# A change to a kernel

A Trainium2 kernel in raw Bass. Each change is traced through the code before it is run; then its result is given, and at the end why.

## The inputs

From the reference program:

~~~python
D_MODEL = 1024
BATCH = 1
SEQ = 512
DEPTH = 2
GRID_W = 64
CTX_LEN = 256
EPS = 1e-6
POOL_WINDOWS = (2, 4, 8, 16)
POOL_GROUPS = len(POOL_WINDOWS)
POOL_GROUP_DIM = D_MODEL // 8
POOL_WIDTH = POOL_GROUPS * POOL_GROUP_DIM
SGU_HEADS = 4
SGU_HEAD_DIM = D_MODEL // 8
SGU_WIDTH = SGU_HEADS * SGU_HEAD_DIM
CHUNK = 128
AB_IN = 2 * POOL_WIDTH + 3 * SGU_WIDTH
AB_MIX = POOL_WIDTH + SGU_WIDTH
FNET_HEADS = 4
FNET_HEAD_DIM = D_MODEL // 8
FNET_WIDTH = FNET_HEADS * FNET_HEAD_DIM
MLA_HEADS = 8
QK_NOPE = 64
QK_ROPE = 32
V_DIM = 64
Q_LORA = D_MODEL // 4
KV_LORA = D_MODEL // 8
MLA_WIDTH = MLA_HEADS * V_DIM
CD_IN = 2 * FNET_WIDTH + Q_LORA + KV_LORA + QK_ROPE + MLA_WIDTH
CD_MIX = FNET_WIDTH + MLA_WIDTH
ROPE_AXIS = QK_ROPE // 2
ROPE_BASE = 10000.0
Q_BLOCK = 128
ALPHA = (2 * DEPTH) ** 0.25
BETA = (8 * DEPTH) ** -0.25
N_EVEN = (DEPTH + 1) // 2
N_ODD = DEPTH // 2
DEPTH_2 = 1
MEM_LEN = 256
NEG_INF = -1e30
CONV_WIDTH = 512
CONV_KERNEL = 31
NSA_HEADS = 8
def setup_inputs(seed=0):
    out = dict(first_inputs(seed))
    for name, value in second_inputs(seed + 1).items():
        if name != "x":
            out[name + "_2"] = value
    return out
def setup_inputs(seed=0):
    import zlib
    import numpy as np
    out = dict(_drawn_inputs(seed))
    spreads = {}
    factors = {'ctx': 8.0,
     'c_ctx': 8.0,
     'ab_b_mod': 8.0,
     'ab_pool_scale': 8.0,
     'ab_sgu_b': 8.0,
     'ab_ln_b': 5.016,
     'cd_b_mod': 8.0,
     'cd_q_norm': 8.0,
     'cd_kv_norm': 8.0,
     'cd_w_q_up': 8.0,
     'cd_w_kv_up': 4.739,
     'cd_ln_b': 4.885,
     'mix_norm_g_2': 6.101,
     'conv_dw_b_2': 3.562,
     'conv_ln_g_2': 6.211,
     'conv_ln_b_2': 7.481,
     'cmp_pos_2': 8.0,
     'cmp_b1_2': 8.0,
     'cmp_b2_2': 8.0,
     'mem_q_norm_g_2': 8.0,
     'mem_kv_norm_g_2': 8.0,
     'peer_norm_g_2': 8.0,
     'peer_w_q_2': 4.14,
     'peer_sub_keys_2': 4.157,
     'peer_u_2': 4.603,
     'peer_v_2': 4.144,
     'final_norm_g_2': 2.823}
    for name, (base, spread) in spreads.items():
        noise = np.random.default_rng([zlib.crc32(name.encode()), seed]).standard_normal(out[name].shape)
        drawn = base * np.exp(spread * noise) if base else spread * noise
        out[name] = __import__('jax').numpy.asarray(drawn.astype(out[name].dtype))
    for name, factor in factors.items():
        out[name] = (out[name] * factor).astype(out[name].dtype)
    return out
~~~

## The kernel

This version passes the check below. Parts that the changes do not touch are left out, as marked.

~~~python
import numpy as np
import concourse.bass as bass
from concourse import mybir
from contextlib import ExitStack
D, L, LC, P = 1024, 512, 256, 128
T = L + LC
KC = D // P
EPS = 1e-6
ALPHA = 4 ** 0.25
NEG = -1e30
SEGS = [(0, L), (L, LC)]
POOL_WINDOWS = (2, 4, 8, 16)
POOL_W = 8 + 512 + 8 + 256
POOL_AT = (8, 528)
HEADS, QK, DV = 8, 96, 64
N_CMP = 31
TAPS = 31
RING = 3
# ... lines 19 to 31 left out
N_BLOCKS = sum(n for _, n in BLOCKS)
FIRST_OF_TWO = sum(n for _, n in BLOCKS[:[name for name, _ in BLOCKS].index("cd_out")])
BLOCK_SLOT = [b if b < 4 else (b - 1) % RING if b < FIRST_OF_TWO else (b - FIRST_OF_TWO + 1) % 2 for b in range(N_BLOCKS)]
N_RING = N_BLOCKS - 4
# ... lines 36 to 45 left out
TILE_FIRST = [min(n for n in range(ITEMS) if ITEM_TILE[n] == t) for t in range(4)]
# ... lines 47 to 50 left out
    out, done = {}, 0
# ... lines 52 to 69 left out
class Jobs:
    def __init__(self):
        self.uses = [0] * 8
        self.next = 0
    def take(self, bank):
        self.uses[bank] += 1
        return bank, self.uses[bank]
    def turn(self, n, avoid=()):
        out = []
        for _ in range(n):
            while self.next in avoid:
                self.next = (self.next + 1) % 8
            out.append(self.take(self.next))
            self.next = (self.next + 1) % 8
        return out
    def align(self):
        self.next = 0
def build(nc, a, out):
# ... lines 88 to 94 left out
    with ctx:
# ... lines 96 to 98 left out
        arena = ctx.enter_context(nc.sbuf_tensor("arena", [P, 195 * KB + 64], fp32))
# ... lines 100 to 106 left out
        def area(kb, *shape, dt=None):
            n = int(np.prod(shape))
            v = arena[:, int(kb * KB):int(kb * KB) + n]
            if dt is not None:
                v = v.bitcast(dt)
            if len(shape) == 2:
                v = v.rearrange("p (a b) -> p a b", b=shape[1])
            elif len(shape) == 3:
                v = v.rearrange("p (a b c) -> p a b c", b=shape[1], c=shape[2])
            elif len(shape) == 4:
                v = v.rearrange("p (a b c d) -> p a b c d", b=shape[1], c=shape[2], d=shape[3])
            return v
        vcol, at = {}, 0
# ... lines 120 to 122 left out
        def vc(name, i=0, n=1):
            return vec[:, vcol[name] + i:vcol[name] + i + n]
# ... lines 125 to 130 left out
        X = area(48, KC, T)
        H = area(72, KC, T)
# ... lines 133 to 135 left out
        POOL_S = [area(96, POOL_W + 8), area(100, POOL_W + 8)]
# ... lines 137 to 144 left out
        RS1 = area(170, T)
        SUM1 = area(144, T)
# ... lines 147 to 153 stand in the diff
        VT = area(136, 6, 512)
        F_IN = area(96, 4, L)
# ... lines 156 to 163 left out
        MIX2 = area(148, 8, L)
        CQ = area(164, 2, L)
# ... lines 166 to 175 stand in the diff
        RSQ = area(92, L)
        RSKV = area(80, T)
        LSQ = area(145, T)
        CQSQ = [area(171, L), area(193, L)]
        RROT = area(195, 32)
        QN = area(96, 4, L)
        QR = area(104, 4, L)
# ... lines 183 to 220 left out
        RSA = area(169, HL)
        MQ = area(96, 2, KC, HL)
# ... lines 223 to 229 stand in the diff
        XA = area(120, KC, HL)
        HNT_A, HNT_B = area(144, 2, D), area(16 * QUERY_SLOT + 8, 2, D)
# ... lines 232 to 256 left out
        mod_ab = sm(48).rearrange("p (c s) -> p c s", s=2)
# ... lines 258 to 260 left out
        sel = sm(2)
# ... lines 262 to 298 left out
        last_var = sm(1)
        last_rstd = sm(1)
# ... lines 301 to 307 stand in the diff
            uc_ready conv_pad conv_tap conv_y cmp_exp cmp_first cmp_ready cmp_pt_used mix_conv
            mem_loaded mem_sq mem_ready subk_loaded fin_loaded idx_ready select_step topk_max topk_exp u_dotted
            gelu_done wgt_ready row_scaled x_turned y_out tok_ready fin_sq fin_sqrt fin_ready
            out_stored pq_full pq_used mem_o_used xb_ready chunks_summed last_sum last_sq last_root last_gain sgu_biased ug_biased row_used p_exp cmp_shifted mask_loaded""".split()
        S = {n: sem(n) for n in names}
        row_full = [sem(f"row_full{i}") for i in range(len(ROW_KB))]
        def bank(j, n=512, lo=0, p0=0, p1=P):
            return psum[p0:p1, j[0] * 512 + lo:j[0] * 512 + lo + n]
        def claim(pe, j):
            if j[1] > 1:
                pe.wait_ge(bank_free[j[0]], j[1] - 1)
        def done(ins, j):
            ins.then_inc(bank_full[j[0]], 1)
        def full(eng, j):
            eng.wait_ge(bank_full[j[0]], j[1])
        def freed(ins, j):
            ins.then_inc(bank_free[j[0]], 1)
        def read_out(eng, jobs):
            last = {}
            for b, n in jobs:
                last[b] = max(n, last.get(b, 0))
# ... lines 329 to 337 stand in the diff
        j_poolw = J.turn(8)
        j_mod_cd_rows = J.turn(1)
# ... lines 340 to 369 left out
        lora = [j[0] for j in j_lora]
        j_dft1 = J.turn(4, lora)
# ... lines 372 to 382 stand in the diff
        j_s1 = [None] * N1
        j_pt1 = [None] * N1
# ... lines 385 to 450 left out
        for hp in range(2, HEADS2):
# ... lines 452 to 460 left out
        first_block, at = {}, 0
# ... lines 462 to 466 left out
        def _(sp):
            sp.dma_start(vec[:, :], a["vec"]).then_inc(S["small_loaded"], 16)
            sp.dma_start(rows[:, :], a["rows"]).then_inc(S["small_loaded"], 16)
            sp.dma_start(ident[:, :], a["ident"]).then_inc(S["small_loaded"], 16)
            def load(b, slot):
                sp.dma_start(slots[slot].rearrange("p a k m -> p (a k m)"), a["weights"][b, :, :])\
                  .then_inc(w_full[slot], 16)
            def load_queries(m):
                if m:
                    sp.wait_ge(S["pq_used"], m)
# ... lines 477 to 489 stand in the diff
            sp.wait_ge(S["u_dotted"], N_ROWS // 2)
            sp.dma_start(FING[:, :], a["final_g"]).then_inc(S["fin_loaded"], 16)
            for m in range(5, 7):
                load_queries(m)
            for t in range(3):
                sp.wait_ge(S["fin_ready"], t + 1)
                sp.dma_start(out[t * P:(t + 1) * P, :].rearrange("t (k d) -> t k d", k=KC), TOKEN[t]).then_inc(S["out_stored"], 16)
            sp.wait_ge(S["fin_ready"], 5)
            sp.dma_start(out[3 * P:4 * P, :], LAST_OUT).then_inc(S["out_stored"], 16)
            sp.wait_ge(S["out_stored"], 64)
        @block.tensor
        def _(pe):
            mm = nc.tensor.matmul
            def weights(name, i):
                b = first_block[name] + i
                slot = BLOCK_SLOT[b]
                pe.wait_ge(w_full[slot], 16 * BLOCK_SLOT[:b + 1].count(slot))
                return slots[slot]
            def feat(j, w, src, lo, n, m=P, ready=None):
                claim(pe, j)
                kc = KC
                for k in range(kc):
                    if ready is not None:
                        pe.wait_ge(S["h_ready"], ready + k + 1)
                    ins = mm(bank(j, n, p1=m), w[:, k, 0:m], src[:, k, lo:lo + n], start=(k == 0), stop=(k == kc - 1))
                done(ins, j)
            def modulation_rows(name, jobs, blocks=range(6)):
                for b in blocks:
                    w = weights(name, b)
                    claim(pe, jobs[b])
                    for k in range(KC):
                        q = k % 4
                        ins = mm(bank(jobs[b], 512, 0, 32 * q, 32 * q + 32), cond[:, k, :], w[:, :, k, :],
                                 start=(k < 4), stop=(k >= 4))
                    done(ins, jobs[b])
                    release_block(jobs[b])
            def modulation_columns(jobs, job, mod_rows, first, n):
                read_out(pe, jobs)
                pe.wait_ge(S["fold_ready"], 1)
                claim(pe, job)
                for c in range(n):
                    ins = mm(bank(job, 2, 2 * c), mod_rows[:, (first + c) * P:(first + c + 1) * P], sel[:, :], start=True, stop=True)
                done(ins, job)
            def release_block(job):
                pe.wait_ge(bank_full[job[0]], job[1])
                pe.sem_inc(S["w_used"], 1)
# ... lines 536 to 547 left out
            def norm_sum(job, src, lo, n, kc, ready, r0):
                claim(pe, job)
                for k in range(kc):
                    pe.wait_ge(ready, r0 + k + 1)
                    ins = mm(bank(job, n), ones[:, :], src[:, k, lo:lo + n], start=(k == 0), stop=(k == kc - 1))
                done(ins, job)
            def norm_parts(job, src, lo, n, kc, ready, r0):
                claim(pe, job)
                for k in range(kc):
                    pe.wait_ge(ready, r0 + k + 1)
# ... lines 558 to 561 left out
            def norm_total(job, part, n, src=PART):
                read_out(pe, [part])
                claim(pe, job)
                done(mm(bank(job, n), FOLD[:, :], src[:, 0:n], start=True, stop=True), job)
# ... lines 566 to 586 stand in the diff
                claim(pe, j)
                for k in range(KC):
                    ins = mm(bank(j), H[:, k, t * P:(t + 1) * P], w[:, :, k, :], start=(k == 0), stop=(k == KC - 1))
# ... lines 590 to 599 left out
            for g in range(4):
                pe.wait_ge(S["pooled"], g + 1)
                for s, (lo, n) in enumerate(SEGS):
                    j = j_poolw[2 * g + s]
                    claim(pe, j)
                    at = POOL_W * g + POOL_AT[s]
# ... lines 606 to 672 left out
            pe.wait_ge(S["folded"], 1)
# ... lines 674 to 693 left out
            for m in range(4):
# ... lines 695 to 697 left out
                for k in range(4):
                    ins = mm(bank(j_fnet[m], HL - 1, HL + 1), FNETW[:, 1, k, m * P:(m + 1) * P], SPEC[:, k, 1:HL],
# ... lines 700 to 721 stand in the diff
                    claim(pe, j)
                    done(mm(bank(j, n), WKVUP[:, hp * P:(hp + 1) * P], CKV[:, lo:lo + n], start=True, stop=True), j)
# ... lines 724 to 737 stand in the diff
                j = j_pt1[i]
                claim(pe, j)
# ... lines 740 to 743 left out
            def values1(i):
                hp, qt = i // 8, i // 2 % 4
# ... lines 746 to 1065 left out
            def weighted_rows(b):
                for i in BATCHES[b]:
                    n, e = divmod(i, 16)
                    t = ITEM_TILE[n]
                    first = n == TILE_FIRST[t] and e == 0
# ... lines 1071 to 1167 left out
        def _(act):
            fn = nc.scalar.activation
            def copy_out(j, dst, n=512, func=ACT.Copy, p0=0, p1=P, free=True, lo=0):
                full(act, j)
                ins = fn(dst, bank(j, n, lo, p0, p1), func)
                if free:
                    freed(ins, j)
            def modulation_rows_out(job, b, dst):
                copy_out(job, dst[:, b * 512:(b + 1) * 512])
            def part_out(job, n):
                copy_out(job, PART[:, 0:n], n)
# ... lines 1179 to 1192 stand in the diff
                fn(X[:, k, :], X[:, k, :], ACT.Copy, scale=ALPHA).then_inc(S["x_scaled"], 1)
            for s, (lo, n) in enumerate(SEGS):
                for c in range(4):
                    at = POOL_W * c + POOL_AT[s]
# ... lines 1197 to 1203 left out
            fn(sgu_rstd[:, :], mv[:, :, 1], ACT.Sqrt, bias=eps_col[:, :]).then_inc(S["sgu_sqrt"], 1)
# ... lines 1205 to 1209 left out
            def squares(dst, src, lo, n, kc, ready=None, r0=0):
                for k in range(kc):
                    if ready is not None:
                        act.wait_ge(ready, r0 + k + 1)
                    fn(dst[:, k, lo:lo + n], src[:, k, lo:lo + n], ACT.Square).then_inc(S["squared"], 1)
            def root(j, dst, n):
                read_out(act, [j])
                fn(dst, NEWTON[:, 0:n], ACT.Abs_reciprocal_sqrt).then_inc(S["rooted"], 1)
            for b in range(4):
                modulation_rows_out(j_mod_cd_rows[b], b, MODR_CD)
            def modulated(s, lo, n, first):
                for k in range(KC):
                    act.wait_ge(S["scaled"], first + k + 1)
                    fn(H[:, k, lo:lo + n], X[:, k, lo:lo + n], ACT.Identity, bias=fold_b[:, k, s:s + 1],
                       scale=fold_g[:, k, s:s + 1]).then_inc(S["h_ready"], 1)
# ... lines 1225 to 1227 left out
            act.wait_ge(S["mod_cd_ready"], 1)
# ... lines 1229 to 1242 left out
            for c in range(2):
                fn(CQSQ[c][:, :], CQ[:, c, :], ACT.Square).then_inc(S["lora_sq"], 1)
# ... lines 1245 to 1261 left out
            root(j_lora[2], RSKV[:, L:T], LC)
            for h in range(4):
                full(act, j_dft2[h])
# ... lines 1265 to 1272 stand in the diff
                    copy_out(j_kup[2 * hp + s], KT[0:64, 2 * hp + 1, lo:lo + n], n, p0=64, p1=P)
            for t in range(6):
                copy_out(j_vup[t], VT[:, t, :])
# ... lines 1276 to 1328 left out
            for kv in range(2):
                full(act, j_hid[kv])
                fn(cmp_bias[:, kv:kv + 1], bank(j_hid[kv], 1, 64), ACT.Identity, bias=vc("cmp_b1", kv)).then_inc(S["cmp_biased"], 1)
                act.wait_ge(S["cmp_biased"], kv + 1)
# ... lines 1333 to 1338 left out
            def cmp_exp(jj):
                act.wait_ge(S["cmp_shifted"], jj + 1)
                fn(PC[:, :, 0:N_CMP], PC[:, :, 0:N_CMP], ACT.Exp, scale=0.125).then_inc(S["cmp_exp"], 1)
# ... lines 1342 to 1386 left out
            for k in range(KC):
                read_out(act, [j_out2[k]])
                fn(SQ[:, k, 0:L], X[:, k, 0:L], ACT.Square).then_inc(S["squared"], 1)
# ... lines 1390 to 1458 left out
            def y_out(t, first=0):
                for q in range(first, 2):
# ... lines 1461 to 1463 left out
                    act.wait_ge(S["y_out"], 2 * t + q + 1 - first)
# ... lines 1465 to 1540 left out
            for q in range(2):
# ... lines 1542 to 1545 left out
                if q == 0:
                    fn(last_var[:, :], last_sq[:, 0:1], ACT.Identity, bias=eps_col[:, :], scale=1.0 / D).then_inc(S["last_root"], 1)
# ... lines 1548 to 1552 left out
            fn(LAST_OUT[:, 512:D], LAST_G[:, 512:D], ACT.Copy, scale=frt[:, 3:4]).then_inc(S["fin_ready"], 1)
        @block.vector
        def _(dve):
            steps = [0]
            v = nc.vector
            def link(ins):
                steps[0] += 1
                ins.then_inc(S["dve_step"], 1)
                dve.wait_ge(S["dve_step"], steps[0])
# ... lines 1562 to 1571 left out
            v.memset(ones[:, :], 1.0).then_inc(S["const_ready"], 1)
            def modulation_sums(job, bias, dst, first, n):
                full(dve, job)
                ins = v.tensor_tensor(dst[:, first:first + n, :], bank(job, 2 * n).rearrange("p (c s) -> p c s", s=2),
# ... lines 1576 to 1594 stand in the diff
                    v.bn_stats(stats[:, 4 * t + h, :], V_tok[:, t, h * P:(h + 1) * P]).then_inc(S["sgu_stats"], 1)
            dve.wait_ge(S["sgu_stats"], 24)
# ... lines 1597 to 1647 left out
            dve.sem_inc(S["mod_cd_ready"], 1)
# ... lines 1649 to 1681 left out
            def scale(rs, buf, lo, n, kc):
# ... lines 1683 to 1725 left out
            v.tensor_tensor(F_IN[:, 1, :], FS[:, 0, :], FS[:, 1, :], ALU.subtract).then_inc(S["folded"], 1)
# ... lines 1727 to 1739 left out
            read_out(dve, j_fg + j_dg)
            for m in range(4):
                j = j_fnet[m]
# ... lines 1743 to 1762 stand in the diff
                link(v.reduce_max(mx[:, c:c + 1], bank(j, n), axis=AX))
                v.tensor_scalar(nmx[:, c:c + 1], mx[:, c:c + 1], -scale, None, ALU.mult).then_inc(S["p_max"], 1)
# ... lines 1765 to 1848 left out
            for n_, j in enumerate(j_qr2 + j_kr2):
                raw = QN[:, n_, :] if n_ < 4 else (KS, KW)[n_ - 4][:, :]
                dst = QR[:, n_, :] if n_ < 4 else raw
# ... lines 1852 to 1893 left out
            def weigh2(p):
# ... lines 1895 to 1897 left out
                for i in (2 * p, 2 * p + 1):
                    hh, qt, br = ITEMS2[i]
                    jj, g = HEAD2[hh]
                    at = 3 * (4 * g + jj) + 1 + br
# ... lines 1902 to 2051 left out
            def dots(b):
                for i in BATCHES[b]:
                    dve.wait_ge(row_full[ROW_PLACE[i]], 16 * ROW_USE[i])
                    u = ROW[ROW_PLACE[i]][:, 0:D]
                    v.tensor_tensor_reduce(out=u, in0=u, in1=HNT[ITEM_TILE[i // 16]][:, :], scale=1.0, scalar=0.0,
                                           op0=ALU.mult, op1=ALU.add, accum_out=DOTS[:, i:i + 1]).then_inc(S["u_dotted"], 1)
# ... lines 2058 to 2097 left out
            for q in range(2):
                half = slice(512 * q, 512 * q + 512)
                full(dve, j_turn[3][q])
                dve.wait_ge(S["last_sq"], q + 1)
                v.tensor_tensor(LAST_G[:, half], bank(j_turn[3][q]), FING[:, half], ALU.mult).then_inc(S["last_gain"], 1)
# ... lines 2103 to 2110 left out
        def _(pool):
            g = nc.gpsimd
            def load(dst, name, ready):
                pool.dma_start(dst, a[name]).then_inc(S[ready], 16)
# ... lines 2115 to 2120 left out
            g.memset(AF[:, 4 * POOL_W:4 * POOL_W + 8], 0.0).then_inc(S["pool_padded"], 1)
            pool.wait_ge(S["h1_dve"], KC)
# ... lines 2123 to 2132 left out
            def follow(ins):
                pool_steps[0] += 1
                ins.then_inc(S["pool_step"], 1)
                pool.wait_ge(S["pool_step"], pool_steps[0])
            pool.wait_ge(S["pool_padded"], 1)
            pool.wait_ge(S["ab_const_loaded"], 64)
            for w_i in range(4):
                w, half = POOL_WINDOWS[w_i], POOL_WINDOWS[w_i] // 2
                read_out(pool, [j_ab_pool[w_i], j_ab_pool[4 + w_i]])
                src, first = AF[:, POOL_W * w_i:POOL_W * w_i + POOL_W + 8], 8 - half
                n = POOL_W - 8 + w
                for i in range(w_i + 1):
                    n -= 2 ** i
                    dst = POOL_S[i % 2]
                    follow(g.tensor_tensor(dst[:, 0:n], src[:, first:first + n], src[:, first + 2 ** i:first + 2 ** i + n], ALU.add))
                    src, first = dst, 0
                for s, (lo, m) in enumerate(SEGS):
                    at = POOL_AT[s] - 8
# ... lines 2151 to 2154 left out
                at = POOL_W * w_i + 8
                follow(g.tensor_scalar(src[:, 0:POOL_W - 8], src[:, 0:POOL_W - 8], 1.0 / w, None, ALU.mult))
                g.tensor_tensor(AF[:, at:at + POOL_W - 8], src[:, 0:POOL_W - 8], AF[:, at:at + POOL_W - 8],
                                ALU.subtract).then_inc(S["pooled"], 1)
                pool.wait_ge(S["pooled"], w_i + 1)
# ... lines 2160 to 2173 left out
            pool.wait_ge(S["h_ready"], 16)
            pool.dma_start(MEMT, a["mem"].rearrange("p (k m) -> p k m", k=KC)).then_inc(S["mem_loaded"], 16)
            read_out(pool, j_krr + j_kr)
# ... lines 2177 to 2182 stand in the diff
                              (RMAT[:, :], "nsa_swap"), (flat2(CMPW2[:, :, :]), "cmp_w2"), (KC2[:, :, 2 * HL:], "cmp_pos")):
                load(dst, name, "nsa_const_loaded")
# ... lines 2185 to 2195 left out
            for c in range(KC):
                g.tensor_copy(XB[:, c, :], X[:, c, HL:L]).then_inc(S["xb_ready"], 1)
            pool.wait_ge(S["xb_ready"], KC)
            read_out(pool, j_mo[0])
            for i in range(N_ROWS):
# ... lines 2201 to 2205 left out
                else:
# ... lines 2207 to 2209 left out
                    elif kb == 80 or kb in (16 * FREE_SLOT, 16 * FREE_SLOT + 8):
                        pool.wait_ge(S["w_used"], N_RING - 2)
# ... lines 2212 to 2227 left out
def constants():
# ... lines 2229 to 2231 left out
    for g, w in enumerate(POOL_WINDOWS):
        half = w // 2
# ... lines 2234 to 2239 left out
    fold[0][1][:, 0] = np.cos(np.pi * np.arange(P))
    dft_c = np.concatenate([np.cos(ac), -np.sin(ac)], axis=1) / np.sqrt(L * P)
    dft_l = np.concatenate([*fold[0], *fold[2], *fold[1], *fold[3], -fold[1][1], fold[1][0], fold[3][1], -fold[3][0]], axis=1)
# ... lines 2243 to 2254 stand in the diff
        for i in range(16):
            first = i < 8
            nsa_swap[64 * g + (i + 8 if first else i - 8), 64 * g + i] = -1.0 if first else 1.0
# ... lines 2258 to 2267 left out
def kernel(**inputs):
# ... lines 2269 to 2276 left out
    out2 = i["w_out_2"][0]
    q2 = np.concatenate([w2[:, 1024 + 64 * h:1088 + 64 * h] for h in heads], axis=1)
# ... lines 2279 to 2285 stand in the diff
        i["ab_w_out"][0],
        i["cd_w_mod"][0][:, 2 * D:3 * D],
        np.concatenate([pad(cd[:, 1024:1440], 512), cd[:, 0:512], cd[:, 512:1024], cd[:, 1440:1952]], axis=1),
        i["cd_w_out"][0], i["w_mem_k_2"][0][:, 0:512],
        np.concatenate([w2[:, 0:1024], q2, kv2[0], kv2[1], kv2[2], kv2[4],
                        *[pad(v2[:, 70 * n:70 * n + 70], P) for n in range(4)]], axis=1),
        i["w_mem_k_2"][0][:, 512:D], i["w_mem_v_2"][0][:, 0:512],
# ... lines 2293 to 2298 stand in the diff
    tok = np.concatenate([x, cx], axis=0)
    def rows_of(w, n):
        return w.reshape(n, P, -1).transpose(1, 0, 2).reshape(P, -1)
# ... lines 2302 to 2315 left out
    arrays = {
# ... lines 2317 to 2319 left out
        "sgu_b": np.broadcast_to(i["ab_sgu_b"][0].reshape(1, -1), (P, 4 * P)),
        "xin": tok.reshape(T, KC, P).transpose(2, 1, 0).reshape(P, KC * T),
# ... lines 2322 to 2328 stand in the diff
        "cmp_w2": i["cmp_w2_2"][0].transpose(1, 0, 2).reshape(P, -1),
        "cmp_pos": i["cmp_pos_2"][0].reshape(2, 16, P).transpose(2, 0, 1),
# ... lines 2331 to 2346 left out
~~~

## The check

Each version is built for the chip and then run in the instruction-level simulator with its race detector on. The run must end, and the outputs must be finite and agree with the reference within bounds. A version can fail by a data race, a semaphore race, a deadlock, NaN or inf, wrong values, a read of memory that it has not written, or a refusal by the build. The simulator fills memory that was never written with NaN and refuses most reads of bytes that still belong to an earlier tile. The race detector takes semaphore waits and drains, with what follows from them, as order. Queue order serves between TensorE's matmuls and transposes, except in the row-tile case below; on another engine it does not order a compute instruction's write after an earlier compute instruction's read, whatever the distance. It also counts as data races, when nothing orders them, two engines on one PSUM bank and 32-partition quadrant, reads included; two matmuls from different row tiles of one tiling mode into one bank and quadrant; and two Pool instructions in which different Q7 cores both read or both write the same 16 partitions, the cores being counted from each operand's start partition. A wait on an engine's compute instruction covers its earlier compute instructions. Most reads of SBUF or PSUM bytes last written under another tensor's name are refused, padding included.

## Change 1, to the kernel above

~~~diff
--- before.py
+++ after.py
@@ -147,7 +147,7 @@
         PART_C = area(148, LC)
         SUM2 = area(96, L)
         MODR_AB = area(144, 2 * D)
-        MODR_GATE = area(191, D)
+        MODR_GATE = area(104, D)
         MODR_CD = area(96, 3 * D)
         KT = area(96, HEADS, T)
         QT = area(120, HEADS, L)
@@ -166,10 +166,11 @@
         CKV = area(168, T)
         KR = area(173, T)
         DFTC = area(176, 256)
-        WQUP = area(177, 2, 768)
-        WKVUP = area(183, D)
-        ROPE = area(187, 2, L)
-        RTMP = area(191, L)
+        WQUP = area(177, 2, D)
+        WKVUP = area(185, D)
+        ROPE = area(189, 2, L)
+        QRT = area(72, 2, L)
+        RTMP = area(76, L)
         NEWTON = ctx.enter_context(nc.sbuf_tensor("newton", [P, 1024], fp32))
         PB = area(80, 2, T)
         PTB = [area(kb, T) for kb in (86, 89, 92, 164)]
@@ -223,7 +224,7 @@
         MO = MQ
         MP = area(160, 2, 2, LC)
         MPT = area(164, 2, 2, HL)
-        RSM = area(192, LC)
+        RSM = area(124, LC)
         HA = area(96, KC, HL)
         HB = area(104, KC, HL)
         XB = area(112, KC, HL)
@@ -301,7 +302,7 @@
         bank_full = [sem(f"bank_full{b}") for b in range(8)]
         bank_free = [sem(f"bank_free{b}") for b in range(8)]
         w_full = [sem(f"w_full{s}") for s in range(RING + 2)]
-        names = """folded cmp_biased pool_step pool_padded pooled w_used small_loaded inputs_loaded const_ready fold_ready dve_step cond_ready mod_ab_ready mod_cd_ready
+        names = """rotated q_rope_ready inputs_hi_loaded folded cmp_biased pool_step pool_padded pooled w_used small_loaded inputs_loaded const_ready fold_ready dve_step cond_ready mod_ab_ready mod_cd_ready
             h1_dve h1_act x_scaled sgu_stats sgu_var sgu_sqrt vn_ready ug_ready ab_const_loaded residual
             centered squared rstd_ready scaled norm_ready h_ready fft_const_loaded mla_const_loaded
             lora_sq lora_ready k_rope_ready p_max p_ready pt_used nsa_const_loaded pos_loaded angles cos_sin rooted
@@ -329,9 +330,15 @@
             for b, n in last.items():
                 eng.wait_ge(bank_free[b], n)
         J = Jobs()
-        j_mod_ab_rows = J.turn(4)
+        j_mod_ab_rows = J.turn(2)
         j_mod_ab = J.turn(1)
-        j_ab_pool = J.turn(8)
+        j_ab_pool = J.turn(4)
+        held = [j[0] for j in j_ab_pool]
+        j_mod_ab_rows += J.turn(2)
+        j_ab_pool += J.turn(2)
+        j_mod_ab += J.turn(1, held)
+        j_ab_pool += [J.take(j_mod_ab_rows[3][0]), J.take(j_mod_ab[1][0])]
+        J.next = held[0]
         j_ab_tok = J.turn(6)
         j_ab_feat = J.turn(24)
         j_gate_rows = J.turn(2)
@@ -372,11 +379,8 @@
         j_dft2 = J.turn(4, lora)
         j_fnet = J.turn(4)
         j_krr = J.turn(1)
-        j_qup, j_qrr = J.turn(1), []
-        for h in range(1, 8):
-            j_qup += J.turn(1)
-            j_qrr += J.turn(1)
-        j_qrr += J.turn(1)
+        j_qrope = J.turn(4)
+        j_qup = J.turn(4)
         j_kup = J.turn(8)
         j_vup = J.turn(6)
         N1 = 32
@@ -477,13 +481,21 @@
                 assert HEAD_OF[2 * [n for n in range(8) if load_of(n) == m][-1]] // 2 == QUERY_LOADS[m]
                 sp.dma_start(PQW[:, :, :, :].rearrange("p a k m -> p (a k m)"), a["weights"][N_RING + QUERY_LOADS[m], :, :])\
                   .then_inc(S["pq_full"], 16)
-            for b in range(N_RING):
-                if b == 4:
-                    sp.dma_start(X[:, :, :].rearrange("p a b -> p (a b)"), a["xin"]).then_inc(S["inputs_loaded"], 16)
+            def load_tokens(half, ready):
+                sp.dma_start(X[:, 4 * half:4 * half + 4, :].rearrange("p a b -> p (a b)"),
+                             a["xin"][:, 4 * half * T:(4 * half + 4) * T]).then_inc(S[ready], 16)
+            load(0, BLOCK_SLOT[0])
+            load(1, BLOCK_SLOT[1])
+            load_tokens(0, "inputs_loaded")
+            sp.wait_ge(S["w_used"], 1)
+            load(4, BLOCK_SLOT[4])
+            load(2, BLOCK_SLOT[2])
+            load(3, BLOCK_SLOT[3])
+            load_tokens(1, "inputs_hi_loaded")
+            for b in range(5, N_RING):
                 if b == N_RING - 1:
                     load_queries(0)
-                if b >= 4:
-                    sp.wait_ge(S["w_used"], max([c for c in range(b) if BLOCK_SLOT[c] == BLOCK_SLOT[b]], default=first_block["out2"] + 1) + 1)
+                sp.wait_ge(S["w_used"], max([c for c in range(b) if BLOCK_SLOT[c] == BLOCK_SLOT[b]], default=first_block["out2"] + 1) + 1)
                 load(b, BLOCK_SLOT[b])
             for m in range(1, 5):
                 load_queries(m)
@@ -566,21 +578,43 @@
             pe.wait_ge(S["small_loaded"], 48)
             pe.wait_ge(S["const_ready"], 1)
             pe.wait_ge(S["cond_ready"], 1)
-            modulation_rows("ab_mod", j_mod_ab_rows, range(4))
-            modulation_columns(j_mod_ab_rows, j_mod_ab[0], MODR_AB, 0, 16)
-            w = weights("ab_in", 0)
-            for s, (lo, n) in enumerate(SEGS):
+            def first_columns(half):
+                read_out(pe, j_mod_ab_rows[2 * half:2 * half + 2])
+                pe.wait_ge(S["fold_ready"], 1)
+                j = j_mod_ab[half]
+                claim(pe, j)
+                for n in range(8):
+                    at = (8 * (n // 4) + 4 * half + n % 4) * P
+                    ins = mm(bank(j, 2, 2 * n), MODR_AB[:, at:at + P], sel[:, :], start=True, stop=True)
+                done(ins, j)
+            def pool_half(s, c, half):
+                lo, m = SEGS[s]
+                j = j_ab_pool[4 * s + c]
+                w = weights("ab_in", 0)
+                if half == 0:
+                    claim(pe, j)
+                if (s, c) == (1, 0):
+                    pe.wait_ge(S["h1_act"], 4 * half + 4)
+                for k in range(4 * half, 4 * half + 4):
+                    if (s, c) == (0, 0):
+                        pe.wait_ge(S["h1_dve"], k + 1)
+                    ins = mm(bank(j, m), w[:, c, k, :], H[:, k, lo:lo + m], start=(k == 0), stop=(k == KC - 1))
+                if half == 1:
+                    done(ins, j)
+            modulation_rows("ab_mod", j_mod_ab_rows, range(2))
+            first_columns(0)
+            for c in range(4):
+                pool_half(0, c, 0)
+            modulation_rows("ab_mod", j_mod_ab_rows, range(2, 4))
+            pool_half(1, 0, 0)
+            pool_half(1, 1, 0)
+            first_columns(1)
+            pool_half(1, 2, 0)
+            pool_half(1, 3, 0)
+            for s in range(2):
                 for c in range(4):
-                    j = j_ab_pool[4 * s + c]
-                    claim(pe, j)
-                    if (s, c) == (1, 0):
-                        pe.wait_ge(S["h1_act"], KC)
-                    for k in range(KC):
-                        if (s, c) == (0, 0):
-                            pe.wait_ge(S["h1_dve"], k + 1)
-                        ins = mm(bank(j, n), w[:, c, k, :], H[:, k, lo:lo + n], start=(k == 0), stop=(k == KC - 1))
-                    done(ins, j)
-            release_block(j)
+                    pool_half(s, c, 1)
+            release_block(j_ab_pool[7])
             w = weights("ab_in", 1)
             for t in range(6):
                 j = j_ab_tok[t]
@@ -700,22 +734,22 @@
                              start=(k == 0), stop=(k == 3))
                 done(ins, j_fnet[m])
             read_out(pe, j_kr)
-            pe.wait_ge(S["mla_const_loaded"], 48)
+            pe.wait_ge(S["mla_const_loaded"], 64)
             claim(pe, j_krr[0])
             done(mm(bank(j_krr[0], L, p1=32), RROT[0:32, 0:32], KR[0:32, 0:L], start=True, stop=True), j_krr[0])
             pe.wait_ge(S["lora_ready"], 4)
-            def rotary_partner(h):
-                read_out(pe, [j_qup[h]])
-                claim(pe, j_qrr[h])
-                done(mm(bank(j_qrr[h], p0=64, p1=96), RROT[64:96, 0:32], QT[64:96, h, :], start=True, stop=True), j_qrr[h])
-            for h in range(8):
-                claim(pe, j_qup[h])
+            for c in range(2):
+                for part in range(2):
+                    j, at = j_qrope[2 * c + part], 512 + 256 * part + P * c
+                    claim(pe, j)
+                    for k in range(2):
+                        ins = mm(bank(j), WQUP[:, k, at:at + P], CQ[:, k, :], start=(k == 0), stop=(k == 1))
+                    done(ins, j)
+            for hp in range(4):
+                claim(pe, j_qup[hp])
                 for k in range(2):
-                    ins = mm(bank(j_qup[h], p1=QK), WQUP[:, k, h * QK:(h + 1) * QK], CQ[:, k, :], start=(k == 0), stop=(k == 1))
-                done(ins, j_qup[h])
-                if h:
-                    rotary_partner(h - 1)
-            rotary_partner(7)
+                    ins = mm(bank(j_qup[hp]), WQUP[:, k, hp * P:(hp + 1) * P], CQ[:, k, :], start=(k == 0), stop=(k == 1))
+                done(ins, j_qup[hp])
             for hp in range(4):
                 for s, (lo, n) in enumerate(SEGS):
                     j = j_kup[2 * hp + s]
@@ -724,14 +758,14 @@
             for t in range(6):
                 claim(pe, j_vup[t])
                 done(mm(bank(j_vup[t]), CKV[:, t * P:(t + 1) * P], WKVUP[:, 512:1024], start=True, stop=True), j_vup[t])
-            read_out(pe, j_kup + j_vup)
+            read_out(pe, j_qup + j_kup + j_vup)
             def scores1(i):
                 h, qt = 2 * (i // 8) + i % 2, i // 2 % 4
                 j = j_s1[i]
                 claim(pe, j)
                 if qt == 0:
                     pe.wait_ge(S["k_rope_ready"], h + 1)
-                    read_out(pe, [j_qrr[h]])
+                    pe.wait_ge(S["q_rope_ready"], h + 1)
                 mm(bank(j), QT[0:QK, h, qt * P:(qt + 1) * P], KT[0:QK, h, 0:512], start=True, stop=True)
                 done(mm(bank(j, 256, 512), QT[0:QK, h, qt * P:(qt + 1) * P], KT[0:QK, h, 512:T], start=True, stop=True), j)
             def transpose1(i):
@@ -1179,14 +1213,14 @@
             act.wait_ge(S["small_loaded"], 48)
             act.wait_ge(S["const_ready"], 1)
             fn(cond[:, :, 0:2], vc("cond", 0, 16).rearrange("p (k s) -> p k s", s=2), ACT.Silu).then_inc(S["cond_ready"], 1)
-            for b in range(4):
-                modulation_rows_out(j_mod_ab_rows[b], b, MODR_AB)
-            act.wait_ge(S["inputs_loaded"], 16)
-            act.wait_ge(S["mod_ab_ready"], 1)
-            act.wait_ge(S["const_ready"], 1)
-            for k in range(KC):
-                fn(H[:, k, L:T], X[:, k, L:T], ACT.Identity, bias=mod_ab[:, k, 1:2], scale=mod_ab[:, 8 + k, 1:2])\
-                    .then_inc(S["h1_act"], 1)
+            for half, loaded in enumerate(("inputs_loaded", "inputs_hi_loaded")):
+                for b in range(2 * half, 2 * half + 2):
+                    modulation_rows_out(j_mod_ab_rows[b], (0, 2, 1, 3)[b], MODR_AB)
+                act.wait_ge(S[loaded], 16)
+                act.wait_ge(S["mod_ab_ready"], half + 1)
+                for k in range(4 * half, 4 * half + 4):
+                    fn(H[:, k, L:T], X[:, k, L:T], ACT.Identity, bias=mod_ab[:, k, 1:2], scale=mod_ab[:, 8 + k, 1:2])\
+                        .then_inc(S["h1_act"], 1)
             act.wait_ge(S["h1_dve"], KC)
             act.wait_ge(S["h1_act"], KC)
             for k in range(KC):
@@ -1265,8 +1299,9 @@
                 fn(SPEC[:, h, 0:HL].rearrange("p (m r) -> p r m", r=4), bank(j_dft2[h], HL).rearrange("p (r m) -> p r m", r=4), ACT.Copy)
                 freed(fn(SPEC[:, h, HL:HL + 1], bank(j_dft2[h], 1, HL), ACT.Copy), j_dft2[h])
             full(act, j_fnet[3])
-            for h in range(8):
-                copy_out(j_qup[h], QT[0:QK, h, :], p1=QK)
+            for hp in range(4):
+                copy_out(j_qup[hp], QT[0:64, 2 * hp, :], p1=64, free=False)
+                copy_out(j_qup[hp], QT[0:64, 2 * hp + 1, :], p0=64, p1=P)
             for hp in range(4):
                 for s, (lo, n) in enumerate(SEGS):
                     copy_out(j_kup[2 * hp + s], KT[0:64, 2 * hp, lo:lo + n], n, p1=64, free=False)
@@ -1576,19 +1611,24 @@
                                       vc(bias, first, n).rearrange("p (c o) -> p c o", o=1).to_broadcast([P, n, 2]), ALU.add)
                 freed(ins, job)
                 read_out(dve, [job])
-            def modulation(job, bias, dst, ready, n=24):
-                modulation_sums(job, bias, dst, 0, n)
-                v.tensor_scalar(dst[:, 8:16, :], dst[:, 8:16, :], 1.0, None, ALU.add).then_inc(ready, 1)
             dve.wait_ge(S["small_loaded"], 48)
             dve.wait_ge(S["const_ready"], 1)
             link(v.reduce_sum(sel[:, :], ident[:, :].rearrange("p (q s) -> p s q", s=32)[:, 0:2, :], axis=AX))
             v.tensor_scalar(FOLD[:, :], ones[:, :], sel[:, 0:1], None, ALU.mult).then_inc(S["fold_ready"], 1)
-            modulation(j_mod_ab[0], "ab_b_mod", mod_ab, S["mod_ab_ready"], 16)
-            dve.wait_ge(S["mod_ab_ready"], 1)
-            dve.wait_ge(S["inputs_loaded"], 16)
-            for k in range(KC):
-                v.tensor_scalar(H[:, k, 0:L], X[:, k, 0:L], mod_ab[:, 8 + k, 0:1], mod_ab[:, k, 0:1], ALU.mult, ALU.add)\
-                    .then_inc(S["h1_dve"], 1)
+            for half, loaded in enumerate(("inputs_loaded", "inputs_hi_loaded")):
+                j = j_mod_ab[half]
+                full(dve, j)
+                for at in (4 * half, 8 + 4 * half):
+                    ins = v.tensor_tensor(mod_ab[:, at:at + 4, :], bank(j, 8, at % 4 + at // 8 * 8).rearrange("p (c s) -> p c s", s=2),
+                                          vc("ab_b_mod", at, 4).rearrange("p (c o) -> p c o", o=1).to_broadcast([P, 4, 2]), ALU.add)
+                freed(ins, j)
+                read_out(dve, [j])
+                v.tensor_scalar(mod_ab[:, at:at + 4, :], mod_ab[:, at:at + 4, :], 1.0, None, ALU.add).then_inc(S["mod_ab_ready"], 1)
+                dve.wait_ge(S["mod_ab_ready"], half + 1)
+                dve.wait_ge(S[loaded], 16)
+                for k in range(4 * half, 4 * half + 4):
+                    v.tensor_scalar(H[:, k, 0:L], X[:, k, 0:L], mod_ab[:, 8 + k, 0:1], mod_ab[:, k, 0:1], ALU.mult, ALU.add)\
+                        .then_inc(S["h1_dve"], 1)
             read_out(dve, j_ab_tok)
             for t in range(6):
                 for h in range(4):
@@ -1743,20 +1783,22 @@
                 full(dve, j)
                 v.tensor_tensor(FG[:, m, 0:HL + 1], bank(j, HL + 1), FG[:, m, 0:HL + 1], ALU.mult)
                 freed(v.tensor_tensor(FG[:, m, HL + 1:L], bank(j, HL - 1, HL + 1)[:, ::-1], FG[:, m, HL + 1:L], ALU.mult), j)
-            dve.wait_ge(S["mla_const_loaded"], 48)
+            dve.wait_ge(S["mla_const_loaded"], 64)
             j = j_krr[0]
             full(dve, j)
             link(v.tensor_tensor(RTMP[0:32, :], bank(j, p1=32), ROPE[0:32, 1, :], ALU.mult))
             link(v.tensor_tensor(KR[0:32, 0:L], KR[0:32, 0:L], ROPE[0:32, 0, :], ALU.mult))
             freed(v.tensor_tensor(KR[0:32, 0:L], KR[0:32, 0:L], RTMP[0:32, :], ALU.add), j)
             read_out(dve, [j])
-            for h in range(8):
-                j = j_qrr[h]
-                full(dve, j)
-                link(v.tensor_tensor(RTMP[64:96, :], bank(j, p0=64, p1=96), ROPE[64:96, 1, :], ALU.mult))
-                link(v.tensor_tensor(QT[64:96, h, :], QT[64:96, h, :], ROPE[64:96, 0, :], ALU.mult))
-                freed(v.tensor_tensor(QT[64:96, h, :], QT[64:96, h, :], RTMP[64:96, :], ALU.add), j)
-                read_out(dve, [j])
+            for c in range(2):
+                jq, jp = j_qrope[2 * c:2 * c + 2]
+                full(dve, jq)
+                freed(v.tensor_tensor(QRT[:, c, :], bank(jq), ROPE[:, 0, :], ALU.mult), jq)
+                full(dve, jp)
+                freed(v.tensor_tensor(RTMP[:, :], bank(jp), ROPE[:, 1, :], ALU.mult), jp)
+                read_out(dve, [jq, jp])
+                v.tensor_tensor(QRT[:, c, :], QRT[:, c, :], RTMP[:, :], ALU.add).then_inc(S["rotated"], 1)
+                dve.wait_ge(S["rotated"], c + 1)
             def row_max(i, j, n, scale):
                 c = i % 8
                 full(dve, j)
@@ -2177,6 +2219,10 @@
             full(pool, j_dft2[3])
             for h in range(8):
                 g.tensor_copy(KT[64:96, h, :], KR[0:32, :]).then_inc(S["k_rope_ready"], 1)
+            for h in range(8):
+                c, q = divmod(h, 4)
+                pool.wait_ge(S["rotated"], c + 1)
+                g.tensor_copy(QT[64:96, h, :], QRT[32 * q:32 * q + 32, c, :]).then_inc(S["q_rope_ready"], 1)
             full(pool, j_o1[3])
             load(POSI[:, :], "positions", "pos_loaded")
             for dst, name in ((flat3(CMPW1[:, :, :, :]), "cmp_w1"), (flat2(CMASK[:, :, :]), "cmp_mask"),
@@ -2243,12 +2289,12 @@
     inv = (np.float32(10000.0) ** (-np.arange(0, 16, 2, dtype=f) / 16)).astype(f)
     rope = np.zeros((P, 2, L), f)
     swap = np.zeros((P, 32), f)
-    for base in (0, 64):
+    for base in range(0, P, 32):
         for i in range(32):
             angle = ((t // 64) if i < 16 else (t % 64)).astype(f) * inv[i % 8]
-            rope[base + i, 0], rope[base + i, 1] = np.cos(angle), np.sin(angle)
             first = i % 16 < 8
-            swap[base + (i + 8 if first else i - 8), i] = -1.0 if first else 1.0
+            rope[base + i, 0], rope[base + i, 1] = np.cos(angle), -np.sin(angle) if first else np.sin(angle)
+            swap[base + (i + 8 if first else i - 8), i] = 1.0
     nsa_swap = np.zeros((P, P), f)
     inv_freq = np.zeros((P, 1), f)
     for g in range(2):
@@ -2279,7 +2325,7 @@
     kv2 = [w2[:, 1536 + P * n:1664 + P * n] for n in range(6)]
     v2 = np.concatenate([kv2[3], kv2[5], w2[:, 2304:2328]], axis=1)
     mats = [
-        i["ab_w_mod"][0][:, 0:2 * D],
+        np.concatenate([i["ab_w_mod"][0][:, n:n + 512] for n in (0, D, 512, D + 512)], axis=1),
         np.concatenate([ab[:, 0:512], ab[:, 1536:2048], ab[:, 512:1024], ab[:, 1024:1536], ab[:, 2048:2560]], axis=1),
         i["ab_w_mod"][0][:, 2 * D:3 * D],
         i["cd_w_mod"][0][:, 0:2 * D],
@@ -2293,6 +2339,7 @@
         np.concatenate([out2[0:512]] + [out2[512 + 64 * h:576 + 64 * h] for h in heads], axis=0),
         i["w_mem_v_2"][0][:, 512:D], i["w_mem_q_2"][0], i["w_mem_o_2"][0], i["peer_w_q_2"][0],
     ]
+    qup, partner = i["cd_w_q_up"][0].reshape(2 * P, HEADS, QK), [64 + (r + 8 if r % 16 < 8 else r - 8) for r in range(32)]
     kvup = i["cd_w_kv_up"][0].reshape(P, HEADS, 2, 64)
     fnet, mirrored = i["cd_fnet_w"][0], (P - np.arange(P)) % P
     x, cx = i["x"][0], i["ctx"][0]
@@ -2322,7 +2369,8 @@
         "mem": i["mem_2"][0].reshape(LC, KC, P).transpose(2, 1, 0).reshape(P, KC * LC),
         "pool_w": i["ab_pool_w"][0].transpose(1, 0, 2).reshape(P, -1),
         "sgu_w": i["ab_sgu_w"][0].transpose(2, 0, 1).reshape(P, -1),
-        "w_q_up": rows_of(i["cd_w_q_up"][0], 2),
+        "w_q_up": rows_of(np.concatenate([qup[:, :, 0:64].reshape(2 * P, -1), qup[:, :, 64:QK].reshape(2 * P, -1),
+                                          qup[:, :, partner].reshape(2 * P, -1)], axis=1), 2),
         "w_kv_up": kvup.transpose(0, 2, 1, 3).reshape(P, D),
         "fnet_w": np.concatenate([rows_of(w, 4) for w in (fnet, fnet.reshape(4, P, -1)[:, mirrored].reshape(fnet.shape))], axis=1),
         "cmp_w1": i["cmp_w1_2"][0].reshape(2, 16, P, P).transpose(2, 0, 1, 3).reshape(P, -1),
~~~

### Trace

1. Hunks in order:
 - Areas: MODR_GATE 191→104, WQUP widened to 2×D, WKVUP 183→185, ROPE 187→189, new QRT at 72, RTMP 191→76, RSM 192→124.
 - Names: `rotated`, `q_rope_ready`, `inputs_hi_loaded`.
 - Jobs: ab rows, columns and pool jobs re-dealt over the banks; `j_qrope` takes 4 and `j_qup` 4.
 - SP: xin in two halves, block 4 loaded before blocks 2 and 3.
 - PE: half-by-half modulation and pool projection; q rope projected with partner columns; `mla_const_loaded` 48→64; scores wait on `q_rope_ready`.
 - ACT: H halves; QT copies by head pair.
 - DVE: modulation halves; rope on 128 partitions; `mla_const_loaded` 48→64.
 - Pool: eight copies into QT[64:96].
 - Host: sign moved from swap to sin; mod and q_up columns reordered.

2. Banks at the start. `J.turn(2)` gives 0, 1; the first column job is 2; the pool jobs are 3 to 6, which are held. The next rows are 7 and 0 (use 2), the pool jobs 1 and 2 (use 2). The second column job avoids 3 to 6 and lands on 7 (use 2). The last pool jobs are 0 (use 3) and 7 (use 3). PE meets bank 0 as row 0, row 3, pool (1,2), and bank 7 as row 2, columns 1, pool (1,3). Take order equals program order on both. `release_block(j_ab_pool[7])` waits for bank_full[7] at 3, and three `done`s reach it.

3. Can the open pool groups lose their partial sums? Banks 3 to 6 stay open while rows use 7 and 0. The Trainium skill's PSUM page makes a first matmul clear only its own 2 KiB bank in the quadrants written. Each open group has its own bank, so k=4 accumulates onto k=3.

4. Start-up cycle? SP loads 0, 1 and half the tokens, then waits `w_used` 1. PE releases block 0 after row 0, so block 4 follows into slot 0. PE's pool half needs w_full[0] at 32 and h1_dve 1 to 4. DVE gets there from columns 0 and `inputs_loaded`. Blocks 2, 3 and the upper tokens have no further wait. `pool_half(1,0,0)` wants h1_act 4; ACT reaches 4 before it needs rows 2 and 3. `pool_half(1,3,0)` needs bank_free[7] at 2: ACT's row copy plus DVE's columns 1. Every wait has an earlier source.

5. Values of the halves. ACT puts blocks 0..3 at (0, 2, 1, 3), matching host slices 0, D, 512, D+512. For half 1, n=0 reads column 4 and n=4 column 12; DVE reads bank offset 4%4+0=0 for at=4 and 0+8 for at=12. After the loop `at` is 8+4*half, the scale part, so +1 lands there. `read_out(dve, [j])` stands before that add. ACT reads cells 0-3 and 8-11 while DVE writes 4-7 and 12-15: disjoint.

6. X is later scaled in place. ACT waits for h1_dve and h1_act at 8, and it has waited for both token semaphores.

7. New areas. WQUP is 8 KiB, 177..185; WKVUP ends at 189; ROPE at 193; CQSQ[1] starts at 193. No overlap there. QRT and RTMP at 72..78 lie in H. DVE writes them after `full(dve, j)` on j_fnet and j_krr, which cover PE's earlier reads of H. Whether FG or another table lies there is in left-out lines. MODR_GATE shares 104..108 with the last third of MODR_CD, and RSM lies in QT and XA; the deciding writers are left out.

8. Rope arithmetic. For c=1, part=1, `at` is 512+256+128=896, ending at 1024. Head h=4c+q occupies partitions 32q..32q+32, which Pool copies to QT[64:96, h]. The partner is r+8 with -sin, or r-8 with +sin; the swap matrix for k loses its sign and rope supplies it. The values agree. RTMP is rewritten at c=1 only after `dve.wait_ge(S["rotated"], c + 1)`. Each DVE product has at most one PSUM input, as the PSUM page requires.

9. Do scores read complete QT? `read_out(pe, j_qup + j_kup + j_vup)` covers rows 0-63, and `q_rope_ready` at h+1 covers 64-95. For h=0 that is after rotated 1, for h=7 after rotated 2. Pool's eight copies wait only on DVE, which waits on PE's qrope jobs.

10. The wait `pe.wait_ge(S["mla_const_loaded"], 64)`, with DVE's twin: who supplies the extra 16? `load(dst, name, ready)` adds 16 per DMA. The diff adds no load and no increment of this semaphore. The Pool hunk adds only copies, and the line offset before it is 42 on both sides (1805-1763 and 2219-2177), so the left-out loads are unchanged.

11. Could four loads have existed already? The old PE and DVE waited for 48, then read RROT, ROPE, WQUP and WKVUP with no later wait on this semaphore printed. The DMA page says a shared count can be filled by another DMA's partial completions. Four unordered loads under a wait of 48 would have left one uncovered, and the earlier version passes. Three loads, 48 in all, is the consistent reading, with one constant under another semaphore. The load list itself is left out, so an ordered fourth load cannot be excluded.

12. Effect if 48 is the total. PE stops before `claim(pe, j_krr[0])`, DVE before `full(dve, j)` on that job. Pool then waits in `read_out(pool, j_krr + j_kr)`, and ACT at its first qup copy. No later load can free them.

13. Ranking. The start-up reordering and the rope arithmetic close. The raised count without a fourth load is met on every schedule and stops PE and DVE for ever. The moved areas are possible races with hidden deciders. A hang is the forecast, held back by the unseen load list.

Verdict before the run: it deadlocks (chance of passing: 32 in 100).

### Result

The version passed the check. It also gave the right result on a Trainium2 chip.

## Why change 1 passed

A near version failed with a data race:

~~~text
RaceCondition: Single-core race (core 0)
WRITE(arena) without proper synchronization with prior op WRITE(arena) that updates mla_const_loaded to 48, but this WRITE only waited on mla_const_loaded >= 0. The prior op is SDMA packets on SWDGE queue 0 (qPoolDynamic) engines 0,1,2,3,4,5,6,7,8,9,10,11,12,13,14,15 (#6 on engine 0).
Prior Instruction I-17553 :  PL DMACopy out=[dt.float32@arena_set+48384:[[49984, 128], [1, 1024]]] in=[dt.float32@in_rope_set:[[1024, 128], [1, 1024]]] queue=qPoolDynamic mode=Copy oob_is_err=True cce_op=AluOpType.bypass single_packet=False ant_dge_precooked=False  update:S[mla_const_loaded]+=16
[cut]
~~~

From that version to this one (the hunks that bear on the fault; 8 others are left out):

~~~diff
--- before.py
+++ after.py
@@ -148,5 +148,5 @@
         SUM2 = area(96, L)
         MODR_AB = area(144, 2 * D)
-        MODR_GATE = area(191, D)
+        MODR_GATE = area(104, D)
         MODR_CD = area(96, 3 * D)
         KT = area(96, HEADS, T)
@@ -225,5 +225,5 @@
         MP = area(160, 2, 2, LC)
         MPT = area(164, 2, 2, HL)
-        RSM = area(192, LC)
+        RSM = area(124, LC)
         HA = area(96, KC, HL)
         HB = area(104, KC, HL)
~~~

The riskiest edit is the layout. WQUP grows to `area(177, 2, D)`, so ROPE moves from 187 to `area(189, 2, L)`. It now fills 189..193.

At its old place, `MODR_GATE = area(191, D)` would fill 191..195 and overlap ROPE by 2 KiB. RSM at 192..193 would lie inside ROPE too. The change moves them to 104 and 124. Before it, ROPE ended at 191, just where MODR_GATE began; that protected the passing kernel.

The near version kept 191 and 192. Its message names the ROPE load: offset 48384 is 189 × 256 elements, with 1024 elements per row, and I-17553 raises `mla_const_loaded` to 48. The later write is cut off. It waited on that semaphore only to 0. That is likely the copy of gate rows into MODR_GATE, which has no reason to wait for MLA constants; RSM is less likely. The rule comes from the message: a write over bytes a DMA fills must be ordered after that DMA's completion, by semaphore waits or drains, or what follows from them.

The wait for 64 is met, since the run ended. The complete diff adds no load, so the increments already existed. The half-by-half start closes as traced in steps 2 to 6.

The trace in hindsight. Step 11 went wrong, and with it step 13, which says that the raised count stops PE and DVE for ever, and the verdict. Step 12 only follows its own condition, that 48 is the total. Step 11, "Three loads, 48 in all, is the consistent reading", took a wait's threshold for the semaphore's total. A wait may stop short of the total, and other ordering for the fourth constant may be among left-out lines. Step 11 itself listed RROT, ROPE, WQUP and WKVUP: four MLA constants, which pointed to 4 × 16 = 64. The count of unchanged load lines in step 10 was right, but shows only that nothing was added, not that 64 is out of reach. The passing run shows the hang of step 12 does not occur.

Step 7 checked the new ranges against each other and left MODR_GATE and RSM as undecided races. It did not ask why they moved: old 191..195 and 192..193 against new ROPE 189..193 answers that from printed lines. The passing version shows no race at their new places.

To carry over. When a buffer grows and shifts its neighbours, compare each shifted range with the old place of every area the change also moves. Do not take a wait's old threshold for the semaphore's total; count the constants that are read behind it.
